# A change to a kernel

A Trainium2 kernel in raw Bass. Each change is traced through the code before it is run; then its result is given, and at the end why.

## The inputs

From the reference program:

~~~python
D_MODEL = 1024
BATCH = 1
SEQ = 512
DEPTH = 2
N_MEM = 256
NORM_EPS = 1e-6
ROPE_THETA = 500000.0
HEAD_DIM = 64
ROT_DIM = HEAD_DIM // 4
BLOCK = 128
LRU_WIDTH = D_MODEL
LRU_HEADS = 4
LRU_HEAD_DIM = LRU_WIDTH // LRU_HEADS
CONV_WIDTH = 4
LRU_C = 8.0
B_HEADS = 8
B_WIDTH = B_HEADS * HEAD_DIM
DILATED_PATTERN = ((128, 1), (512, 4), (2048, 16))
C_HEADS = 16
C_KV_HEADS = 2
C_WINDOW = 128
C_Q_WIDTH = C_HEADS * HEAD_DIM
C_KV_WIDTH = C_KV_HEADS * HEAD_DIM
C_QKV = C_Q_WIDTH + 2 * C_KV_WIDTH
XA_HEADS = 4
XA_HEAD_DIM = 128
XA_WIDTH = XA_HEADS * XA_HEAD_DIM
D_FF = -(-8 * D_MODEL // (3 * 256)) * 256
AB_IN = 2 * LRU_WIDTH + 3 * B_WIDTH
AB_SPLITS = (LRU_WIDTH, 2 * LRU_WIDTH, 2 * LRU_WIDTH + B_WIDTH, 2 * LRU_WIDTH + 2 * B_WIDTH)
AB_OUT = LRU_WIDTH + B_WIDTH
N_EVEN = (DEPTH + 1) // 2
N_ODD = DEPTH // 2
NEG = -1e30
kernel_name = "hybrid_rglru_dilated_swa_sink_block"
~~~

The reference program's inputs, by name, type and shape:

~~~text
x: float32 [1, 512, 1024]
mem: float32 [1, 256, 1024]
mix_norm: float32 [2, 1024]
ab_w_in: float32 [1, 1024, 3584]
lru_conv_w: float32 [1, 4, 1024]
lru_conv_b: float32 [1, 1024]
lru_wa: float32 [1, 4, 256, 256]
lru_ba: float32 [1, 4, 256]
lru_wx: float32 [1, 4, 256, 256]
lru_bx: float32 [1, 4, 256]
lru_lambda: float32 [1, 1024]
ab_w_out: float32 [1, 1536, 1024]
c_w_qkv: float32 [1, 1024, 1280]
c_b_qkv: float32 [1, 1280]
c_sinks: float32 [1, 16]
c_w_out: float32 [1, 1024, 1024]
c_b_out: float32 [1, 1024]
xa_norm: float32 [2, 1024]
xa_mem_norm: float32 [2, 1024]
xa_wq: float32 [2, 1024, 512]
xa_wkv: float32 [2, 1024, 1024]
xa_wo: float32 [2, 512, 1024]
ffn_norm: float32 [2, 1024]
ffn_w_gate_up: float32 [2, 1024, 5632]
ffn_w_down: float32 [2, 2816, 1024]
final_norm: float32 [1024]
~~~

## The kernel

This version passes the check below. Parts that the changes do not touch are left out, as marked.

~~~python
import concourse.bass as bass
from concourse import mybir
from contextlib import ExitStack
F32 = mybir.dt.float32
F32R = mybir.dt.float32r
ALU = mybir.AluOpType
ACT = mybir.ActivationFunctionType
AX = mybir.AxisListType
P = 128
T = 512
D = 1024
DB = D // P
TB = T // P
M = 256
MB = M // P
LRU_HEADS = 4
B_HEADS = 8
C_HEADS = 16
HD = 64
XH = 4
D_FF = 2816
# ... lines 22 to 25 left out
BANK = 512
SLOTS = 4
CHUNK = (12, 10)
# ... lines 29 to 69 left out
def xattn_plan():
    return dict(scores=[(i, 0, M, M * i) for i in range(TB)], reduces=[(0, TB, M)], probs=[(M * i, M) for i in range(TB)],
                turns=[(M * i + P * j, BANK * j + P * i) for j in range(MB) for i in range(TB)],
                t_width=MB * BANK, values=[(j, BANK * j, 0, T, j == 0) for j in range(MB)], width=TB * M)
# ... lines 74 to 87 left out
def trunk(nc, x, mem, w_in, w_gates, w_out0, w_qkv, w_out1, xa_wq, xa_wkv, xa_wo, w_gate_up, w_down,
          vectors, gains, mask0, mask1, rope_cos, rope_sin, identity, out):
    ctx = ExitStack()
    with ctx:
        base = 16512
        top = [base]
        def at(name, shape, dt, offset):
            return nc.alloc_sbuf_tensor_at(name, shape, dt, offset=offset)
# ... lines 96 to 100 left out
        z_raw, z_wh = zone(SLOTS * 4096), zone(SLOTS * 4096)
        z_fh, z_fl = zone(4 * CHUNK[0] * T), zone(4 * CHUNK[0] * T)
        z_x, z_y = zone(4 * DB * T), zone(4 * DB * T)
        z_q, z_k, z_v = zone(8192), zone(8192), zone(8192)
        z_mk, z_mv = zone(4096), zone(4096)
# ... lines 106 to 116 left out
        mem_hi = [at("mem_hi0", [P, DB, M], F32R, z_y), f_hi[:, 8:12, :].rearrange("p a (b n) -> p (a b) n", n=M)]
        mem_lo = [at("mem_lo0", [P, DB, M], F32R, z_y + 8192), f_lo[:, 8:12, :].rearrange("p a (b n) -> p (a b) n", n=M)]
        xc = at("xc", [P, DB, T], F32, z_x)
        q1 = at("q1", [P, DB, T], F32, z_x)
# ... lines 121 to 123 left out
        rope1 = [at(f"rope1_{i}", [P, T], F32, z_y + 4096 + 2048 * i) for i in range(2)]
        mem_x1 = at("mem_x1", [P, DB, M], F32, z_y + 8192)
        mem_x0 = at("mem_x0", [P, DB, M], F32, z_v)
# ... lines 127 to 132 stand in the diff
        m1 = at("m1", [P, 2 * TB * P], F32, z_k + 4096)
        rope0 = [at(f"rope0_{i}", [P, T], F32, z_fh + 2048 * (8 + i)) for i in range(2)]
        pack0 = [at(f"pack0_{i}", [P, T], F32, o) for i, o in enumerate((z_fh + 2048 * 11, z_fl + 2048 * 8))]
        m0 = at("m0", [P, TB * P], F32, z_fl + 2048 * 11)
        v0 = at("v0", [P, TB, 512], F32, z_v)
        k1_in = at("k1_in", [P, T], F32, z_v)
        v1_t = at("v1_t", [P, T], F32, z_v + 2048)
        v1 = at("v1", [P, TB, P], F32, z_v + 4096)
        mk = at("mk", [P, XH, M], F32, z_mk)
        mv = at("mv", [P, MB, 512], F32, z_mv)
# ... lines 143 to 149 stand in the diff
        acc = at("acc", [P, T], F32, z_const + 4096)
        rstd = at("rstd", [P, T], F32, z_const + 6144)
        ident = at("ident", [P, P], F32, z_const + 8192)
# ... lines 153 to 155 left out
        small = at("small", [P, 8 * 8], F32, z_small)
# ... lines 157 to 165 left out
        ps = ctx.enter_context(nc.psum_tensor("ps", [P, 8, BANK], F32))
        flat = ps[:, :, :].rearrange("p b n -> p (b n)")
        def bank(group, m):
            return (group % 2) * 4 + m
        def sem(name):
            return ctx.enter_context(nc.semaphore(name))
        def v(name, m=0, n=1):
            return vec[:, COL[name] + m:COL[name] + m + n]
        s_ident, s_vec, s_rope, s_mask = [sem(n) for n in ("s_ident", "s_vec", "s_rope", "s_mask")]
# ... lines 175 to 207 left out
        s_qkv1, s_qkv1b, s_q1_done = sem("s_qkv1"), sem("s_qkv1_biased"), sem("s_q1_done")
        s_pack, s_spread = [sem(f"s_pack{i}") for i in range(3)], [sem(f"s_spread{i}") for i in range(3)]
        s_rot = sem("s_packs_rotated")
# ... lines 211 to 217 stand in the diff
        ATTN = {}
        for name in ("xattn0", "xattn1"):
            a = dict(name=name, heads=XH, **xattn_plan())
            a["bank"] = lambda i, g=GROUP0[name]: (i + 4 * (g % 2)) % 8
# ... lines 222 to 229 stand in the diff
            ATTN[name] = a
        mx = dict(name="mixer", **mixer_plan())
        mx_bank = lambda i, g=GROUP0["mixer"]: (i + 4 * (g % 2)) % 8
        mx["s_banks"], mx["k_banks"] = [mx_bank(0), mx_bank(1)], [mx_bank(2), mx_bank(3)]
        mx["t_banks"], mx["o_banks"] = [mx_bank(4), mx_bank(5)], [mx_bank(6), mx_bank(7)]
        wide = 4 * mx["width"]
        early = [z_fh, z_fh + wide, z_fh + 2 * wide, z_fl]
        mx["prob"] = [at(f"prob_mixer{n}", [P, mx["width"]], F32, o)
                      for n, o in enumerate(early + early[:2] + [z_zh + 4 * wide, z_zh + 5 * wide])]
        early = [z_fl + wide, z_fl + 2 * wide]
        mx["prob_t"] = [at(f"prob_t_mixer{n}", [P, mx["width"]], F32, o)
                        for n, o in enumerate(early + early + [z_zh + wide * i for i in range(4)])]
        assert 3 * wide <= 4 * DB * T and z_zh + 6 * wide <= z_raw
# ... lines 243 to 256 left out
        wn = dict(name="window", **window_plan())
# ... lines 258 to 262 left out
        homes = early + [z_zh + wide * (n % 6) for n in range(C_HEADS - 6)]
        wn["prob"] = [at(f"prob_window{n}", [P, wn["width"]], F32, o) for n, o in enumerate(homes)]
        homes = [z_q, z_q + wide, z_mv]
# ... lines 266 to 287 left out
        def _(sp):
            def load_x(i):
                src = x[2 * P * i:2 * P * (i + 1), :].rearrange("(a p) n -> p a n", p=P)
                sp.dma_start(h[:, 2 * i:2 * i + 2, :], src).then_inc(s_x[i], 16)
            seen = [0]
            def unit(u, parts):
# ... lines 294 to 297 left out
                for lo, hi, src in parts:
                    sp.dma_start(raw[:, u_static % SLOTS, :, lo:hi], src).then_inc(s_raw[u_static % SLOTS], 32 // len(parts))
# ... lines 300 to 351 left out
            for i in range(Y_UNITS):
                src = w_in[4 * P * (i % 2):4 * P * (i % 2 + 1), D + 256 * (i // 2):D + 256 * (i // 2) + 256]
                src = src.rearrange("(a p) n -> p a n", p=P)
# ... lines 355 to 357 left out
            for l in (0, 1):
                if l:
# ... lines 360 to 362 left out
                    for j in range(2):
                        src = w_qkv[4 * P * j:4 * P * (j + 1), D:D + 256].rearrange("(a p) n -> p a n", p=P)
                        unit(UNIT0["qkv_kv"] + j, [(0, 256, src[:, 0:2, :]), (256, 512, src[:, 2:4, :])])
                    for i in range(Q_UNITS):
                        src = w_qkv[4 * P * (i % 2):4 * P * (i % 2 + 1), 512 + 256 * (i // 2):512 + 256 * (i // 2) + 256]
                        src = src.rearrange("(a p) n -> p a n", p=P)
# ... lines 369 to 378 left out
                if l == 0:
                    sp.wait_ge(ATTN["xattn0"]["s_filler"], MB)
                    sp.dma_start(mem_x1[:], mem.rearrange("(a p) n -> p a n", p=P)).then_inc(s_mem, 16)
                else:
                    sp.wait_ge(ATTN["xattn1"]["s_filler"], MB)
                    sp.dma_start(gain[:], gains).then_inc(s_vec, 16)
# ... lines 385 to 387 left out
            for t in range(TB):
                for half in range(2):
                    c = slice(half * BANK, (half + 1) * BANK)
                    sp.wait_ge(s_fin_o[half], t + 1)
# ... lines 392 to 394 left out
        def _(pool):
# ... lines 396 to 420 left out
            def high_part(u, slot):
                pool.wait_ge(s_raw[slot], (u - slot + SLOTS) * (32 // SLOTS))
                pool.sem_inc(s_begun, 1)
                pool.tensor_scalar(w_hi[:, slot], raw[:, slot], 1.0, 1.0, ALU.mult, ALU.mult).then_inc(s_hi, 1)
# ... lines 425 to 479 left out
        def _(pe):
# ... lines 481 to 487 left out
            def group(g_static, g, u0_static, u0, units, rhs, done, n=T, before=None, hook=None, first=0, last=None,
                      attention_told=False, only=False, hook_at=None):
                for j in range(first, units if last is None else last):
# ... lines 491 to 497 left out
                    half = (u0_static + j) % SLOTS
# ... lines 499 to 534 left out
            def ahead(name, units, rhs, done, ready, told=True):
                g0, u0 = GROUP0[name], UNIT0[name]
                return lambda j: group(g0, g0, u0, u0, units, rhs, done, before=ready, first=j, last=j + 1,
                                       attention_told=told)
            def norm_sum(norm, g):
# ... lines 540 to 547 left out
                pe.matmul(ps[:, bank(g, 3), :], ones[:], acc[:], start=True, stop=True).then_inc(s_sum, 1)
            def memory_sum(norm, g):
                pe.wait_ge(s_ms, 5)
                pe.wait_ge(s_free[g % 2], free_needed(g))
                pe.matmul(ps[:, bank(g, 2), 0:M], ones[:], mem_rstd[:], start=True, stop=True)
                for t in range(MB):
                    ins = pe.matmul(ps[:, bank(g, 3), t:t + 1], mem_rstd[:, t * P:(t + 1) * P], ones[:, 0:1],
                                    start=True, stop=True)
                ins.then_inc(s_mem_sum, 1)
            def z(k):
                return z_hi[:, k, :], z_lo[:, k, :]
            def f(k):
# ... lines 560 to 578 stand in the diff
                    if n >= 1:
                        pe.wait_ge(a["s_pt"], 2 * n)
                    t0 = a["bank"](4) * BANK
                    for src, dst in a["turns"]:
                        ins = pe.transpose(flat[:, t0 + dst:t0 + dst + P], a["prob"][n % 3][:, src:src + P], ident[:])
                        if n == 2 and (src, dst) == a["turns"][0]:
                            ins.then_inc(s_used, 1)
# ... lines 586 to 599 stand in the diff
                pe.wait_ge(s_free[(g + 1) % 2], free_needed(g + 1))
                fill(0)
                scores(2)
                fill(1)
# ... lines 604 to 615 stand in the diff
            def memory_keys(l, units, halves=(0, 1)):
                a, u0 = (mx, UNIT0["mixer"] + Y_UNITS) if l == 0 else (wn, UNIT0["window"] + Q_UNITS)
                for j in units:
                    pe.wait_ge(s_ml, DB * l + 2 * j + 2)
                    pe.wait_ge(s_lo, u0 + j + 1)
                    half = (u0 + j) % SLOTS
                    for m in [2 * e + i for e in halves for i in range(2)]:
                        o = ps[:, a["k_banks"][m // 2], (m % 2) * M:(m % 2 + 1) * M]
                        for kk in range(2):
                            k = 2 * j + kk
                            mh, ml = mem_hi[l][:, k, :], mem_lo[l][:, k, :]
                            whi, wlo = w_hi[:, half, kk, P * m:P * (m + 1)], w_lo[:, half, kk, P * m:P * (m + 1)]
                            ins = pe.matmul(o, whi, mh, start=k == 0 and m % 2 == 0, stop=False, skip_group_check=True)
                            if m == 0 and kk == 0:
                                ins.then_inc(s_used, 1)
                            pe.matmul(o, whi, ml, start=False, stop=False, skip_group_check=True)
# ... lines 632 to 643 stand in the diff
                        mh, ml = mem_h[:, k, t * P:(t + 1) * P], mem_l[:, k, t * P:(t + 1) * P]
                        ins = pe.matmul(o, mh, w_hi[:, half, kk, :], start=k == 0, stop=False)
                        if j and t == 0 and kk == 0:
                            ins.then_inc(s_used, 1)
                        pe.matmul(o, mh, w_lo[:, half, kk, :], start=False, stop=False)
                        ins = pe.matmul(o, ml, w_hi[:, half, kk, :], start=False, stop=k == DB - 1)
                    if j == 3:
                        ins.then_inc(a["s_filler"], 1)
# ... lines 652 to 698 left out
            def mixer_turns(p, e, c):
# ... lines 700 to 711 left out
                ins.then_inc(mx["s_turned"], 1)
# ... lines 713 to 764 left out
            for l in (0, 1):
                if l:
# ... lines 767 to 770 left out
                    for j in range(2):
                        pe.wait_ge(s_lo, u0 + j + 1)
                        half = (u0 + j) % SLOTS
# ... lines 774 to 781 left out
                    def window_scores(p, c):
# ... lines 783 to 785 left out
                        x_ = 2 * p + c
                        if x_:
                            pe.wait_ge(wn["s_max"], 2 * x_)
# ... lines 789 to 797 left out
                    def window_turns(p, e, c):
# ... lines 799 to 809 left out
                        ins.then_inc(wn["s_turned"], 1)
# ... lines 811 to 912 left out
                    out1_unit(3)
                    stage("out1", 4, f, s_done["out1"], out1[4], first=4)
# ... lines 915 to 923 stand in the diff
                          norm=f"ffn{l}" if c == 0 else None)
                    tiles = D_FF // P * l + sum(CHUNK[:c])
                    if (l, c) != (1, 1):
                        stage(f"down{l}{c}", CHUNK[c] // 2, f, s_done[f"down{l}{c}"],
                              ready=lambda k: pe.wait_ge(s_ff_lo, tiles + k + 1))
            last_g, last_u, last_units = GROUP0["down11"], UNIT0["down11"], CHUNK[1] // 2
            def turn_residual(half):
                pe.wait_ge(s_free[(last_g + half) % 2], free_needed(last_g + half))
                for t in range(TB):
                    for m in range(4):
                        pe.matmul(ps[:, bank(last_g + half, t), P * m:P * (m + 1)], h[:, 4 * half + m, P * t:P * (t + 1)],
                                  ident[:], start=m == 0, stop=False, is_transpose=True, skip_group_check=True)
            def rows_of_unit(half, j, t):
# ... lines 937 to 950 left out
                if j == last_units - 1:
                    ins.then_inc(s_rows[half], 1)
# ... lines 953 to 964 left out
        def _(dve):
# ... lines 966 to 968 left out
            def low_part(u, u_static):
                slot = u_static % SLOTS
                dve.wait_ge(s_hi, u + 1)
                dve.tensor_tensor(w_lo[:, slot], raw[:, slot], w_hi[:, slot].bitcast(F32), ALU.subtract).then_inc(s_lo, 1)
# ... lines 973 to 976 left out
            def residual(norm, done, bias=None, group0=0, norm_next=True, units=()):
                turn = split_turns(*units) if done else {}
                def low(m):
                    dve.wait_ge(s_zh, NORM[norm] * DB + m + 1)
                    dve.scalar_tensor_tensor(z_lo[:, m, :], h[:, m, :], v(f"g_{norm}", m), z_hi[:, m, :].bitcast(F32),
                                             ALU.mult, ALU.subtract).then_inc(s_zl, 1)
# ... lines 983 to 1035 left out
            def memory_one_over_rms():
                dve.wait_ge(s_ms, 7)
                link(dve.reciprocal(mem_rstd[:], mem_rstd[:]))
                link(dve.reciprocal(small[:, 0:2], small[:, 2:4]))
            def memory_low(l, tiles=range(DB)):
                for m in tiles:
                    dve.wait_ge(s_mh, DB * l + m + 1)
                    dve.scalar_tensor_tensor(mem_lo[l][:, m, :], (mem_x0, mem_x1)[l][:, m, :], v(f"g_mem{l}", m),
                                             mem_hi[l][:, m, :].bitcast(F32), ALU.mult, ALU.subtract).then_inc(s_ml, 1)
            def keys_scaled(a):
                for n in range(XH):
# ... lines 1047 to 1062 stand in the diff
                    dve.wait_ge(a["s_scores"], n + 1)
                    s0 = BANK * (a["bank"](0) + 2 * (n % 2))
                    (c, k, w), = a["reduces"]
                    link(dve.tensor_reduce(st[:, 0, 0:TB], flat[:, s0 + c:s0 + c + k * w].rearrange("p (k w) -> p k w", w=w),
                                           AX.X, ALU.max, negate=True))
                    dve.tensor_scalar(st[:, 1, 0:TB], st[:, 0, 0:TB], a["scale"], None, ALU.mult).then_inc(a["s_max"], 1)
                def denominator(n):
                    st = stat[:, n % 3]
# ... lines 1071 to 1082 stand in the diff
                denominator(1)
                maxima(2)
                low_to(u0 + 4)
                turned(0)
# ... lines 1087 to 1100 stand in the diff
                output(a, 3, 3)
                dve.wait_ge(a["s_o_lo"], XH)
                dve.nop().then_inc(s_free[(GROUP0[a["name"]] + 1) % 2], 4)
# ... lines 1104 to 1107 left out
            lam, S = v("lam", 0, DB), [small[:, 8 * i:8 * i + 8] for i in range(8)]
            link(dve.scalar_tensor_tensor(S[1], lam, -1.0, lam, ALU.mult, ALU.max))
            link(dve.tensor_scalar(S[1], S[1], -1.0, None, ALU.mult))
# ... lines 1111 to 1125 left out
            def conv_low(m):
                dve.wait_ge(s_xch, m + 1)
                dve.tensor_tensor(f_lo[:, m, :], xc[:, m, :], f_hi[:, m, :].bitcast(F32), ALU.subtract).then_inc(s_xcl, 1)
# ... lines 1129 to 1148 left out
            def gated(m):
                dve.wait_ge(s_gate, m + 1)
                dve.tensor_tensor(xc[:, m, :], gate_i[:, m % 2, :], xc[:, m, :], ALU.mult).then_inc(s_gx, 1)
            def softplus():
# ... lines 1153 to 1165 left out
                dve.tensor_scalar(S[6], S[6], -LRU_C, None, ALU.mult).then_inc(s_sp, 1)
# ... lines 1167 to 1176 left out
            def decay(m):
                dve.wait_ge(s_at, m + 1)
                dve.scalar_tensor_tensor(lru_r[:, m, :], lru_d[:, m % 4, :], 1.0, lru_r[:, m, :], ALU.add,
                                         ALU.mult).then_inc(s_lq, 1)
# ... lines 1181 to 1184 left out
            def y_tile(m):
# ... lines 1186 to 1188 left out
                dve.tensor_tensor(y_in[:, m % 2, :], ps[:, mx["k_banks"][m % 2], :], rstd[:], ALU.mult).then_inc(s_y, 1)
            def rec(m):
                dve.wait_ge(s_yg, m + 1)
                dve.tensor_tensor(xc[:, m, :], xc[:, m, :], y_in[:, m % 2, :], ALU.mult).then_inc(s_rec, 1)
            def rec_low(m):
                dve.wait_ge(s_rech, m + 1)
                dve.tensor_tensor(f_lo[:, m, :], xc[:, m, :], f_hi[:, m, :].bitcast(F32), ALU.subtract).then_inc(s_recl, 1)
# ... lines 1196 to 1213 left out
            def mixer_maxima(s):
                p, c = divmod(s, 3)
                if p == 2 and c == 0:
                    dve.wait_ge(mx["s_turned"], 6)
# ... lines 1218 to 1229 left out
            def mixer_copied(p, e, c):
                n = 2 * p + e
                dve.wait_ge(mx["s_turned"], 3 * n + c + 1)
# ... lines 1233 to 1235 left out
                dve.tensor_copy(mx["prob_t"][n][:, c0:c0 + w],
                                ps[:, mx["t_banks"][(3 * n + c) % 2], 0:w]).then_inc(mx["s_pt_dve"], 1)
            for s in range(STEPS + 6):
# ... lines 1239 to 1249 left out
                if s == STEPS:
                    keys_scaled(mx)
                    dve.wait_ge(mx["s_filled"], XH)
# ... lines 1253 to 1269 left out
            for l in (0, 1):
                if l:
# ... lines 1272 to 1283 left out
                    def window_maxima(p, c):
                        st = stat0[:, p % 3]
                        if c == 0 and p >= 6:
                            dve.wait_ge(wn["s_turned"], 4 * (p - 2))
# ... lines 1288 to 1302 left out
                    def window_copied(p, e):
                        n = 2 * p + e
                        dve.wait_ge(wn["s_turned"], 2 * n + 1)
# ... lines 1306 to 1308 left out
                        dve.tensor_copy(wn["prob_t"][n][:, 0:w], ps[:, wn["t_banks"][0], 0:w]).then_inc(wn["s_pt_dve"], 1)
# ... lines 1310 to 1375 left out
                    dve.wait_ge(wn["s_filled"], XH)
# ... lines 1377 to 1385 left out
                    output(wn, 5, 5)
                    output(wn, 6, 6)
# ... lines 1388 to 1390 left out
                    output(wn, 7, 7)
                    low_to(wn_unit + 13)
                    low_to(wn_unit + 14)
                    dve.wait_ge(wn["s_o_lo"], PAIRS)
                    dve.nop().then_inc(s_free[(GROUP0["window"] + 1) % 2], 4)
# ... lines 1396 to 1405 stand in the diff
                for c in range(2):
                    g0 = GROUP0[f"up{l}{c}"]
# ... lines 1408 to 1410 left out
                    def ff_group(i, s, g_static):
                        n = n0 + 2 * i + s
                        b0 = (g_static % 2) * 4
                        def low_next(r):
                            low_part(up0 + 6 + r + 4 * s + 8 * i, up0 + 6 + r + 4 * s)
                        for p in range(2):
                            dve.wait_ge(s_ff, 4 * n + p + 1)
                            dve.tensor_tensor(ff_g[:, p, :], ps[:, b0 + p, :], rstd[:], ALU.mult).then_inc(s_ff_gate, 1)
                        low_next(0)
                        for p in range(2):
                            dve.wait_ge(s_ff, 4 * n + p + 3)
                            dve.tensor_tensor(ff_u[:, p, :], ps[:, b0 + 2 + p, :], rstd[:], ALU.mult).then_inc(s_ff_up, 1)
# ... lines 1423 to 1426 left out
                        for p in range(2):
                            dve.wait_ge(s_ff_silu, 2 * n + p + 1)
                            dve.tensor_tensor(ff_u[:, p, :], ff_g[:, p, :], ff_u[:, p, :], ALU.mult).then_inc(s_ff_prod, 1)
                        for p in range(2):
                            tile = bass.ds(4 * i + (2 * s + p), 1)
                            dve.wait_ge(s_ff_hi, 2 * n + p + 1)
                            dve.tensor_tensor(f_lo[:, tile, :], ff_u[:, p:p + 1, :], f_hi[:, tile, :].bitcast(F32),
                                              ALU.subtract).then_inc(s_ff_lo, 1)
# ... lines 1435 to 1452 left out
            for t in range(TB):
                dve.wait_ge(s_sq, len(NORMS) * DB + t + 1)
                dve.tensor_tensor(y_out[:, t, 0:BANK], ps[:, bank(last_g, t), :], gain[:, 0:BANK], ALU.mult).then_inc(s_gained, 1)
            low_to(last_u + 8)
            dve.tensor_scalar(small[:, 8:12], small[:, 0:4], 1.0 / D, EPS, ALU.mult, ALU.add).then_inc(s_mean, 1)
            low_to(last_u + 10)
            for t in range(TB):
                dve.wait_ge(s_rms, len(NORMS) + t + 1)
                dve.reciprocal(small[:, 16 + t:17 + t], small[:, 12 + t:13 + t]).then_inc(s_rstd, 1)
                dve.wait_ge(s_rstd, len(NORMS) + t + 1)
                dve.scalar_tensor_tensor(y_out[:, t, BANK:], ps[:, bank(last_g + 1, t), :], small[:, 16 + t:17 + t],
                                         gain[:, BANK:], ALU.mult, ALU.mult).then_inc(s_fin_o[1], 1)
        @block.scalar
        def _(act):
            def residual(norm):
# ... lines 1468 to 1483 left out
                if norm == "mix0":
                    act.wait_ge(s_tok_sum, 1)
                    act.activation(rms_tok[:, 0:TB], ps[:, bank(GROUP0["in_x"] + 1, 2), 0:TB], ACT.Sqrt, bias=v("eps"),
                                   scale=1.0 / D).then_inc(s_tok_rms, 1)
                act.activation(sq[:, 0, :], ps[:, rms_bank[norm], :], ACT.Sqrt, bias=v("eps"),
                               scale=1.0 / D).then_inc(s_rms, 1)
# ... lines 1490 to 1498 left out
            def memory_root():
                act.wait_ge(s_mem_sum, 1)
                b = bank(GROUP0["gates"], 2)
                act.activation(mem_rstd[:], ps[:, b, 0:M], ACT.Sqrt, bias=v("eps"), scale=1.0 / D).then_inc(s_ms, 1)
                act.activation(small[:, 2:4], ps[:, b + 1, 0:MB], ACT.Sqrt, bias=v("eps"), scale=1.0 / D).then_inc(s_ms, 1)
# ... lines 1504 to 1506 left out
                    act.activation(mem_hi[l][:, m, :], (mem_x0, mem_x1)[l][:, m, :], ACT.Identity,
                                   scale=v(f"g_mem{l}", m)).then_inc(s_mh, 1)
# ... lines 1509 to 1515 stand in the diff
                    if n >= 3:
                        act.wait_ge(a["s_turned"], n - 2)
                    s0 = BANK * (a["bank"](0) + 2 * (n % 2))
                    for i, (c, w) in enumerate(a["probs"]):
                        ins = act.activation(a["prob"][n % 3][:, c:c + w], flat[:, s0 + c:s0 + c + w], ACT.Exp,
                                             bias=st[:, 1, i:i + 1], scale=a["scale"], accum_out=st[:, 2, i:i + 1])
                    ins.then_inc(a["s_exp"], 1)
                    act.wait_ge(a["s_exp"], n + 1)
                    act.nop().then_inc(a["s_read"], 1)
                def turned(n):
# ... lines 1526 to 1544 stand in the diff
            act.dma_start(ident[:], identity).then_inc(s_ident, 16)
            act.wait_ge(s_const, 1)
            act.activation(root[:], ones[:, 0:1], ACT.Sqrt)
# ... lines 1548 to 1550 left out
            for m0_ in (0, 4):
                for i in range(5):
# ... lines 1553 to 1557 left out
                    if i >= 1:
                        act.wait_ge(s_xc, m)
                        act.activation(f_hi[:, m - 1, :], xc[:, m - 1, :], ACT.Copy).then_inc(s_xch, 1)
            memory_root()
            act.wait_ge(s_sp_e, 1)
            act.activation(small[:, 16:24], small[:, 8:16], ACT.Exp).then_inc(s_sp_e, 1)
            def qk_gathered(i, x_):
                for t in range(4):
                    act.wait_ge(s_qk, 4 * i + t + 1)
                    act.dma_start(pack0[i][32 * t:32 * t + 32, :], x_[HD - ROT:HD + ROT, t, :]).then_inc(s_pack[i], 16)
            def qk_spread(i, x_):
                act.wait_ge(s_rot, i + 1)
                for t in range(4):
                    act.dma_start(x_[HD - ROT:HD + ROT, t, :], pack0[i][32 * t:32 * t + 32, :]).then_inc(s_spread[i], 16)
            qk_gathered(0, q0)
            for hd in range(LRU_HEADS):
                g = GROUP0["gates"] + hd
                act.wait_ge(s_done["gates"], 4 * (hd + 1))
                for p in range(2):
                    m = 2 * hd + p
                    act.activation(lru_r[:, m, :], ps[:, bank(g, p), :], ACT.Sigmoid, bias=v("ba", m)).then_inc(s_act, 1)
                    if m >= 2:
                        act.wait_ge(s_gx, m - 1)
                    act.activation(gate_i[:, p, :], ps[:, bank(g, 2 + p), :], ACT.Sigmoid, bias=v("bx", m)).then_inc(s_gate, 1)
# ... lines 1582 to 1587 left out
            for m in range(DB):
# ... lines 1589 to 1592 left out
                act.activation(lru_r[:, m, :], lru_r[:, m, :], ACT.Tanh, scale=small[:, 56:64][:, m:m + 1]).then_inc(s_at, 1)
# ... lines 1594 to 1609 left out
            def rec_high(m):
                act.wait_ge(s_rec, m + 1)
                act.activation(f_hi[:, m, :], xc[:, m, :], ACT.Copy).then_inc(s_rech, 1)
# ... lines 1613 to 1621 left out
            def mixer_copied(p, e, c):
                n = 2 * p + e
                act.wait_ge(mx["s_turned"], 3 * n + c + 1)
# ... lines 1625 to 1629 left out
                act.activation(mx["prob_t"][n][:, c0:c0 + w], ps[:, mx["t_banks"][(3 * n + c) % 2], 0:w],
                               ACT.Copy).then_inc(mx["s_pt_act"], 1)
            for s in range(STEPS + 5):
# ... lines 1633 to 1642 left out
                if s == STEPS:
                    act.wait_ge(mx["s_turned"], 18)
# ... lines 1645 to 1647 left out
            for l in (0, 1):
                if l:
                    def bias(t, n, x_):
                        act.wait_ge(s_qkv1, n)
                        act.activation(x_, x_, ACT.Identity, bias=v("b_qkv", t)).then_inc(s_qkv1b, 1)
# ... lines 1653 to 1679 left out
                    def window_copied(p, e):
                        n = 2 * p + e
                        act.wait_ge(wn["s_turned"], 2 * n + 2)
# ... lines 1683 to 1685 left out
                        act.activation(wn["prob_t"][n][:, c0:c0 + w], ps[:, wn["t_banks"][1], 0:w],
                                       ACT.Copy).then_inc(wn["s_pt_act"], 1)
# ... lines 1688 to 1703 left out
                    act.activation(v1[:, :, :].rearrange("p a n -> p (a n)"), ps[:, wn["t_banks"][0], :],
                                   ACT.Copy).then_inc(s_v1, 1)
# ... lines 1706 to 1739 left out
                    output(wn, 4, 4)
# ... lines 1741 to 1744 left out
                    output(wn, 5, 5)
                    window_exps(7, 1)
                    window_copied(6, 1)
                    window_copied(7, 0)
                    output(wn, 6, 6)
# ... lines 1750 to 1756 stand in the diff
                    def ff_group(i, s):
                        n = n0 + 2 * i + s
# ... lines 1759 to 1761 left out
                        for p in range(2):
                            act.wait_ge(s_ff_prod, 2 * n + p + 1)
                            act.activation(f_hi[:, bass.ds(4 * i + (2 * s + p), 1), :], ff_u[:, p:p + 1, :],
                                           ACT.Copy).then_inc(s_ff_hi, 1)
# ... lines 1766 to 1775 left out
            def row_squares(half, t):
                act.wait_ge(s_rows[half], t + 1)
                n = TB * half + t
                act.activation(row_sq[:, n, :], ps[:, bank(last_g + half, t), :], ACT.Square,
                               accum_out=small[:, n:n + 1]).then_inc(s_sq, 1)
# ... lines 1781 to 1784 left out
            for t in range(TB):
                row_squares(1, t)
                act.wait_ge(s_sq, len(NORMS) * DB + TB + t + 1)
                act.activation(small[:, 12 + t:13 + t], small[:, TB + t:TB + t + 1], ACT.Sqrt, bias=small[:, 8 + t:9 + t],
                               scale=1.0 / D).then_inc(s_rms, 1)
                act.wait_ge(s_gained, t + 1)
                act.wait_ge(s_rstd, len(NORMS) + t + 1)
                act.activation(y_out[:, t, 0:BANK], y_out[:, t, 0:BANK], ACT.Copy,
                               scale=small[:, 16 + t:17 + t]).then_inc(s_fin_o[0], 1)
# ... lines 1794 to 1846 left out
~~~

## The check

Each version is built for the chip and then run in the instruction-level simulator with its race detector on. The run must end, and the outputs must be finite and agree with the reference within bounds. A version can fail by a data race, a semaphore race, a deadlock, NaN or inf, wrong values, a read of memory that it has not written, or a refusal by the build. The simulator fills memory that was never written with NaN and refuses most reads of bytes that still belong to an earlier tile. The race detector takes semaphore waits and drains, with what follows from them, as order. Queue order serves between TensorE's matmuls and transposes, except in the row-tile case below; on another engine it does not order a compute instruction's write after an earlier compute instruction's read, whatever the distance. It also counts as data races, when nothing orders them, two engines on one PSUM bank and 32-partition quadrant, reads included; two matmuls from different row tiles of one tiling mode into one bank and quadrant; and two Pool instructions in which different Q7 cores both read or both write the same 16 partitions, the cores being counted from each operand's start partition. A wait on an engine's compute instruction covers its earlier compute instructions. Most reads of SBUF or PSUM bytes last written under another tensor's name are refused, padding included.

## Change 1, to the kernel above

~~~diff
--- before.py
+++ after.py
@@ -127,6 +127,9 @@
         mem_sq = at("mem_sq", [P, DB, M], F32, z_y + 8192)
         q0 = at("q0", [P, 4, T], F32, z_q)
         qx = at("qx", [P, 4, T], F32, z_q)
+        qx_hi, qx_lo = at("qx_hi", [P, 4, T], F32R, z_v), at("qx_lo", [P, 4, T], F32R, z_q)
+        mk_hi, mk_lo = at("mk_hi", [P, XH, M], F32R, z_k), at("mk_lo", [P, XH, M], F32R, z_mk)
+        mv_hi, mv_lo = at("mv_hi", [P, MB, 512], F32R, z_k + 4096), at("mv_lo", [P, MB, 512], F32R, z_mv)
         xpad = [at(f"xpad{i}", [P, T + CONV], F32, z_k + 2080 * i) for i in range(2)]
         k0 = at("k0", [P, 4, T], F32, z_k)
         k1 = at("k1", [P, 2, T], F32, z_k)
@@ -143,7 +146,7 @@
         gate_i = at("gate_i", [P, 2, T], F32, z_mk)
         lru_d = at("lru_d", [P, 4, T], F32, z_mk)
         y_in = at("y_in", [P, 2, T], F32, z_mv)
-        gain = at("gain", [P, D], F32, z_x)
+        gain = at("gain", [P, D], F32, z_x + 8192)
         row_sq = at("row_sq", [P, 2 * TB, BANK], F32, z_zh)
         y_out = at("y_out", [P, TB, D], F32, z_zl)
         sq = at("sq", [P, 2, T], F32, z_const)
@@ -211,7 +214,8 @@
         s_v1p, s_v1 = sem("s_v1_turned"), sem("s_v1")
         s_ms, s_mem_sum = sem("s_mem_rms"), sem("s_mem_sum")
         s_mh, s_ml = sem("s_mem_hi"), sem("s_mem_lo")
-        s_xq = sem("s_xq")
+        s_xq, s_xh, s_xl = sem("s_xq"), sem("s_cross_hi"), sem("s_cross_lo")
+        s_pth = sem("s_prob_turned_hi")
         s_rows, s_fin_o = [sem("s_rows_left"), sem("s_rows_right")], [sem("s_final_left"), sem("s_final_right")]
         s_gained, s_mean = sem("s_left_gained"), sem("s_left_mean")
         s_out = sem("s_out")
@@ -222,8 +226,10 @@
             a["o_banks"], a["scale"] = [a["bank"](i) for i in (6, 7)], P ** -0.5
             a["prob"] = [at(f"prob_{name}{i}", [P, a["width"]], F32, z_zh + 4 * a["width"] * i) for i in range(3)]
             z_turned = z_zh + 12 * a["width"]
-            a["prob_t"] = [at(f"prob_t_{name}{i}", [P, a["t_width"]], F32, z_turned + 4 * a["t_width"] * i) for i in range(3)]
-            assert z_turned + 12 * a["t_width"] <= z_raw
+            homes = [z_turned, z_turned + 8 * a["t_width"], z_x]
+            a["prob_th"] = [at(f"prob_th_{name}{i}", [P, a["t_width"]], F32R, o) for i, o in enumerate(homes)]
+            a["prob_tl"] = [at(f"prob_tl_{name}{i}", [P, a["t_width"]], F32R, o + 4 * a["t_width"]) for i, o in enumerate(homes)]
+            assert z_turned + 16 * a["t_width"] <= z_raw
             for s in ("scores", "max", "read", "exp", "rden", "prob", "turned", "pt", "head", "o_hi", "o_lo",
                       "filler", "filled"):
                 a["s_" + s] = sem(f"s_{name}_{s}")
@@ -560,19 +566,25 @@
                 return f_hi[:, k, :], f_lo[:, k, :]
             def z_ready(norm):
                 return lambda k: pe.wait_ge(s_zl, NORM[norm] * DB + k + 1)
-            def attention(a, q, key, value, ready, fill, next_unit):
+            def attention(a, l, fill, next_unit):
                 g = GROUP0[a["name"]]
                 pe.wait_ge(s_free[g % 2], free_needed(g))
                 def scores(n):
-                    ready(n)
+                    if n == 0:
+                        pe.wait_ge(s_xl, 8 * l + 2)
+                    pe.wait_ge(s_xl, 8 * l + 2 + n + 1)
                     if n >= 2:
                         pe.wait_ge(a["s_read"], n - 1)
                     b0 = BANK * (a["bank"](0) + 2 * (n % 2))
                     for i, k0_, nk, c in a["scores"]:
-                        ins = pe.matmul(flat[:, b0 + c:b0 + c + nk], q(n)[:, i * P:(i + 1) * P],
-                                        key(n)[:, k0_:k0_ + nk], start=True, stop=True)
+                        o = flat[:, b0 + c:b0 + c + nk]
+                        qh, ql = qx_hi[:, n, i * P:(i + 1) * P], qx_lo[:, n, i * P:(i + 1) * P]
+                        kh, kl = mk_hi[:, n, k0_:k0_ + nk], mk_lo[:, n, k0_:k0_ + nk]
+                        ins = pe.matmul(o, qh, kh, start=True, stop=False)
                         if n == 0 and i == 0:
                             ins.then_inc(s_used, 1)
+                        pe.matmul(o, qh, kl, start=False, stop=False)
+                        ins = pe.matmul(o, ql, kh, start=False, stop=True)
                     ins.then_inc(a["s_scores"], 1)
                 def turns(n):
                     pe.wait_ge(a["s_prob"], n + 1)
@@ -586,14 +598,17 @@
                     ins.then_inc(a["s_turned"], 1)
                 def values(n):
                     pe.wait_ge(a["s_pt"], 2 * (n + 1))
-                    if n == 0:
-                        pe.wait_ge(a["s_filled"], 2)
                     if n >= 2:
                         pe.wait_ge(a["s_o_lo"], n - 1)
                     last = len(a["values"]) - 1
                     for x_, (j, src, q0_, nq, start) in enumerate(a["values"]):
-                        ins = pe.matmul(ps[:, a["o_banks"][n % 2], q0_:q0_ + nq], value(n, j),
-                                        a["prob_t"][n % 3][:, src:src + nq], start=start, stop=x_ == last)
+                        if n == 0:
+                            pe.wait_ge(s_xl, 8 * l + 6 + j + 1)
+                        o, c = ps[:, a["o_banks"][n % 2], q0_:q0_ + nq], slice(P * n, P * (n + 1))
+                        th, tl = a["prob_th"][n % 3][:, src:src + nq], a["prob_tl"][n % 3][:, src:src + nq]
+                        pe.matmul(o, mv_hi[:, j, c], th, start=start, stop=False)
+                        pe.matmul(o, mv_hi[:, j, c], tl, start=False, stop=False)
+                        ins = pe.matmul(o, mv_lo[:, j, c], th, start=False, stop=x_ == last)
                     ins.then_inc(a["s_head"], 1)
                 scores(0)
                 scores(1)
@@ -604,12 +619,13 @@
                 turns(0)
                 scores(3)
                 fill(2)
+                fill(3, (0,))
                 turns(1)
-                fill(3)
+                fill(3, (1,))
                 turns(2)
                 values(0)
+                turns(3)
                 values(1)
-                turns(3)
                 values(2)
                 next_unit(0)
                 values(3)
@@ -632,12 +648,12 @@
                             ins = pe.matmul(o, wlo, mh, start=False, stop=k == DB - 1, skip_group_check=True)
                         if j == 3 and m % 2:
                             ins.then_inc(a["s_filler"], 1)
-            def memory_values(l, j):
+            def memory_values(l, j, tiles=range(MB)):
                 a, u0 = ATTN[f"xattn{l}"], UNIT0[f"xattn{l}"]
                 mem_h, mem_l = mem_hi[l], mem_lo[l]
                 pe.wait_ge(s_lo, u0 + j + 1)
                 half = (u0 + j) % SLOTS
-                for t in range(MB):
+                for t in tiles:
                     o = ps[:, a["o_banks"][t], :]
                     for kk in range(2):
                         k = 2 * j + kk
@@ -915,9 +931,7 @@
                 stage(f"xq{l}", 4, z, s_done[f"xq{l}"], ready=z_ready(f"xa{l}"), norm=f"xa{l}")
                 ax = ATTN[f"xattn{l}"]
                 xo = (f"xo{l}", 2, f, s_done[f"xo{l}"], lambda k: pe.wait_ge(ax["s_o_lo"], k + 1))
-                attention(ax, lambda n: qx[:, n, :], lambda n: mk[:, n, :],
-                          lambda n, j: mv[:, j, P * n:P * (n + 1)], lambda n: pe.wait_ge(s_xq, XH * l + n + 1),
-                          lambda j: memory_values(l, j), ahead(*xo))
+                attention(ax, l, lambda j, tiles=range(MB): memory_values(l, j, tiles), ahead(*xo))
                 stage(*xo, first=1)
                 for c in range(2):
                     stage(f"up{l}{c}", 4, z, s_ff, ready=z_ready(f"ffn{l}") if c == 0 else None,
@@ -1047,16 +1061,26 @@
                     dve.wait_ge(a["s_filler"], n // 2 + 1)
                     dve.tensor_tensor(mk[:, n, :], ps[:, a["k_banks"][n // 2], (n % 2) * M:(n % 2 + 1) * M], mem_rstd[:],
                                       ALU.mult).then_inc(a["s_filled"], 1)
-            def values_scaled(a):
-                for t in range(MB):
-                    dve.wait_ge(a["s_filler"], t + 1)
-                    dve.tensor_scalar(mv[:, t, :], ps[:, a["o_banks"][t], :], small[:, t:t + 1], None,
-                                      ALU.mult).then_inc(a["s_filled"], 1)
+            def keys_low(l):
+                for b in range(2):
+                    dve.wait_ge(s_xh, 8 * l + b + 1)
+                    dve.tensor_tensor(mk_lo[:, 2 * b:2 * b + 2, :], mk[:, 2 * b:2 * b + 2, :],
+                                      mk_hi[:, 2 * b:2 * b + 2, :].bitcast(F32), ALU.subtract).then_inc(s_xl, 1)
+            def values_scaled(a, t):
+                dve.wait_ge(a["s_filler"], t + 1)
+                dve.tensor_scalar(mv[:, t, :], ps[:, a["o_banks"][t], :], small[:, t:t + 1], None,
+                                  ALU.mult).then_inc(a["s_filled"], 1)
+            def values_low(l, t):
+                dve.wait_ge(s_xh, 8 * l + 6 + t + 1)
+                dve.tensor_tensor(mv_lo[:, t, :], mv[:, t, :], mv_hi[:, t, :].bitcast(F32), ALU.subtract).then_inc(s_xl, 1)
+            def query_low(l, t):
+                dve.wait_ge(s_xh, 8 * l + 2 + t + 1)
+                dve.tensor_tensor(qx_lo[:, t, :], qx[:, t, :], qx_hi[:, t, :].bitcast(F32), ALU.subtract).then_inc(s_xl, 1)
             def output(a, tile, k):
                 dve.wait_ge(a["s_o_hi"], tile + 1)
                 dve.tensor_tensor(f_lo[:, k, :], ps[:, a["o_banks"][tile % 2], :], f_hi[:, k, :].bitcast(F32),
                                   ALU.subtract).then_inc(a["s_o_lo"], 1)
-            def attention(a):
+            def attention(a, l):
                 u0 = UNIT0[a["name"]]
                 def maxima(n):
                     st = stat[:, n % 3]
@@ -1071,12 +1095,15 @@
                     dve.wait_ge(a["s_exp"], n + 1)
                     dve.reciprocal(st[:, 4, 0:TB], st[:, 2, 0:TB]).then_inc(a["s_rden"], 1)
                 def turned(n):
-                    dve.wait_ge(a["s_turned"], n + 1)
                     if n >= 3:
                         dve.wait_ge(a["s_head"], n - 2)
-                    t0 = a["bank"](4) * BANK
-                    dve.tensor_copy(a["prob_t"][n % 3][:, BANK:], flat[:, t0 + BANK:t0 + 2 * BANK]).then_inc(a["s_pt"], 1)
+                    for half in range(2):
+                        dve.wait_ge(s_pth, 2 * XH * l + 2 * n + half + 1)
+                        c, t0 = slice(BANK * half, BANK * (half + 1)), (a["bank"](4) + half) * BANK
+                        dve.tensor_tensor(a["prob_tl"][n % 3][:, c], flat[:, t0:t0 + BANK],
+                                          a["prob_th"][n % 3][:, c].bitcast(F32), ALU.subtract).then_inc(a["s_pt"], 1)
                 maxima(0)
+                query_low(l, 3)
                 maxima(1)
                 low_to(u0 + 3)
                 denominator(0)
@@ -1087,14 +1114,17 @@
                 denominator(2)
                 maxima(3)
                 low_to(u0 + 5)
+                values_scaled(a, 0)
                 turned(1)
+                values_low(l, 0)
                 denominator(3)
-                values_scaled(a)
+                values_scaled(a, 1)
+                values_low(l, 1)
                 turned(2)
+                output(a, 0, 0)
                 low_to(u0 + 6)
-                output(a, 0, 0)
+                turned(3)
                 output(a, 1, 1)
-                turned(3)
                 low_to(u0 + 7)
                 output(a, 2, 2)
                 low_to(u0 + 8)
@@ -1396,10 +1426,13 @@
                     residual("xa1", s_done["out1"], bias="b_out", group0=GROUP0["out1"],
                              units=(UNIT0["out1"] + 4, UNIT0["xq1"]))
                 one_over_rms(f"xa{l}")
+                keys_low(l)
                 for t in range(4):
                     scaled(qx[:, t, :], GROUP0[f"xq{l}"], t, s_done[f"xq{l}"], t + 1)
                     dve.nop().then_inc(s_xq, 1)
-                attention(ATTN[f"xattn{l}"])
+                    if t:
+                        query_low(l, t - 1)
+                attention(ATTN[f"xattn{l}"], l)
                 residual(f"ffn{l}", s_done[f"xo{l}"], group0=GROUP0[f"xo{l}"],
                          units=(UNIT0[f"xo{l}"] + 2, UNIT0[f"up{l}0"]))
                 one_over_rms(f"ffn{l}")
@@ -1509,7 +1542,7 @@
             def output(a, tile, k):
                 act.wait_ge(a["s_head"], tile + 1)
                 act.activation(f_hi[:, k, :], ps[:, a["o_banks"][tile % 2], :], ACT.Copy).then_inc(a["s_o_hi"], 1)
-            def attention(a):
+            def attention(a, l):
                 def exps(n):
                     st = stat[:, n % 3]
                     act.wait_ge(a["s_max"], n + 1)
@@ -1526,19 +1559,33 @@
                     act.wait_ge(a["s_turned"], n + 1)
                     if n >= 3:
                         act.wait_ge(a["s_head"], n - 2)
-                    t0 = a["bank"](4) * BANK
-                    act.activation(a["prob_t"][n % 3][:, 0:BANK], flat[:, t0:t0 + BANK], ACT.Copy).then_inc(a["s_pt"], 1)
+                    for half in range(2):
+                        t0 = (a["bank"](4) + half) * BANK
+                        act.activation(a["prob_th"][n % 3][:, BANK * half:BANK * (half + 1)], flat[:, t0:t0 + BANK],
+                                       ACT.Copy).then_inc(s_pth, 1)
+                def values_high(t):
+                    act.wait_ge(a["s_filled"], t + 1)
+                    act.activation(mv_hi[:, t, :], mv[:, t, :], ACT.Copy).then_inc(s_xh, 1)
+                act.wait_ge((mx, wn)[l]["s_filled"], XH)
+                for b in range(2):
+                    act.activation(mk_hi[:, 2 * b:2 * b + 2, :].rearrange("p a n -> p (a n)"),
+                                   mk[:, 2 * b:2 * b + 2, :].rearrange("p a n -> p (a n)"), ACT.Copy).then_inc(s_xh, 1)
+                for t in range(4):
+                    act.wait_ge(s_xq, XH * l + t + 1)
+                    act.activation(qx_hi[:, t, :], qx[:, t, :], ACT.Copy).then_inc(s_xh, 1)
                 exps(0)
                 exps(1)
                 exps(2)
                 turned(0)
                 exps(3)
                 act.nop().then_inc(s_free[GROUP0[a["name"]] % 2], 4)
+                values_high(0)
                 turned(1)
+                values_high(1)
                 turned(2)
                 output(a, 0, 0)
+                turned(3)
                 output(a, 1, 1)
-                turned(3)
                 output(a, 2, 2)
                 output(a, 3, 3)
             act.dma_start(vec[:], vectors).then_inc(s_vec, 16)
@@ -1750,7 +1797,7 @@
                     window_copied(7, 1)
                     output(wn, 7, 7)
                     residual("xa1")
-                attention(ATTN[f"xattn{l}"])
+                attention(ATTN[f"xattn{l}"], l)
                 residual(f"ffn{l}")
                 for c in range(2):
                     n0 = (D_FF // P * l + sum(CHUNK[:c])) // 2
~~~

### Trace

1. Hunks in diff order.
- New tensors: qx_hi (z_v), qx_lo (z_q), mk_hi (z_k), mk_lo (z_mk), mv_hi (z_k+4096), mv_lo (z_mv).
- gain moves to z_x+8192.
- New semaphores: s_xh, s_xl, s_pth.
- prob_t splits into prob_th and prob_tl, three pairs, the last at z_x.
- PE scores and values become three F32R products. fill(3) splits by tile, and turns(3) moves ahead of values(1).
- memory_values takes `tiles`.
- DVE gains keys_low, query_low and values_low, a per-tile values_scaled, and a subtracting turned.
- ACT gains the high parts, and turned now covers both halves.
- Call sites pass `l`.

2. Sizes. qx_hi is 4·512·4 = 8192 bytes, exactly z_v. mk_hi is 4·256·4 = 4096 and mv_hi is 2·512·4 = 4096, which fill z_k. t_width is 1024, so each th or tl takes 4096 bytes. Pair 0 sits at z_zh+12288, pair 1 at z_zh+20480, and pair 1 ends at z_zh+28672. The zone lines are left out, but the assert would pass on that. Pair 2 covers z_x to z_x+8192, and gain covers z_x+8192 to z_x+12288, inside 16384.

3. Does the s_xl count match? The DVE increments per layer are two from keys_low, four from query_low and two from values_low, so 8. For l=0, `scores(0)` waits for 2 and then 3, and scores(3) waits for 6. Values wait for 7 and 8. For l=1 these become 10, 11, 14, 15 and 16. The order of increments is keys, queries 0, 1, 2 (in the t loop), query 3 (after maxima(0)), then values. maxima(0) needs only scores(0), which needs 3, and that is already reached. The s_xh order on ACT is the same: keys 1-2, queries 3-6, values 7-8. DVE waits `8 * l + 2 + t + 1` and `8 * l + 6 + t + 1` agree with it. Each semaphore has one incrementing engine.

4. In-place low parts: can qx_lo[t] be written while qx[t] is being read? query_low(t) waits for ACT's qx_hi[t], whose instruction is the only other reader. ACT itself waits for s_xq, which is raised after `scaled`. PE no longer reads qx; it reads qx_lo and qx_hi under their own names, behind s_xl. DVE is behind s_xh, so ACT's write of qx_hi reaches PE transitively. keys_low b=0 writes heads 0-1 while ACT may read heads 2-3, which are disjoint. mv follows the same pattern per tile.
tensor_tensor has no two-port mode according to the Trainium skill's VectorE page, so an exact overlap raises no split-half hazard.

5. Accumulation bits. Scores put i=0 in columns 0-255 and i=1 in 256-511 of one bank. Each group runs start, middle, stop before the next start. The Trainium skill's PSUM page says that first_mm clears bits and not data, so the finished i=0 survives. In values, j=0 starts and the other five matmuls accumulate, the last one carrying stop. memory_values(3,(0,)) and (3,(1,)) touch o_banks 0 and 1 separately. `a["s_filler"]` is inside the t loop, so it is raised once per call and still totals MB.

6. Removed wait: `pe.wait_ge(a["s_filled"], 2)`. values(0) starts in o_bank 0, which DVE's values_scaled(0) reads. The new wait s_xl ≥ 8l+7 comes from values_low(0), which waits on ACT's values_high(0), which waits on s_filled ≥ 1. That closes bank 0. values(1) starts bank 1 after the j=1 wait for 8l+8, which closes it likewise. DVE reading bank 0 while PE runs fill(3,(1,)) into bank 1 involves different banks.

7. The turned banks. ACT copies half 0 and then half 1, with s_pth at 8l+2n+1 and +2. DVE takes half 0 after the first, while ACT is on the other bank. s_pt rises by two per head, now all from DVE. turns(n) waits for 2n, which covers DVE's reads, and through s_pth ACT's too. values(n) waits for 2(n+1), which covers both tl halves and th. Reuse at n=3 of pair 0 waits for s_head ≥ 1 on both engines.

8. Weight slots. s_used is raised in fill(1), fill(2) and fill(3,(0,)) at t == 0, and at the first transpose of turns(2). Does fill(3,(1,)) read its slot after release? The release of unit 3 is at turns(2), which PE issues after it, and scores(0) still releases the preceding unit through its first matmul. The count per attention is unchanged.

9. Deadlock walk.
- PE: scores 0,1; fill 0; scores 2; fill 1; turns 0; scores 3; fill 2; fill(3,0); turns 1; fill(3,1); turns 2; values 0; turns 3; values 1; values 2; next unit; values 3.
- DVE reaches values_scaled(0) after low_to(u0+5). That needs pool's unit u0+4, released at fill(1), which is past. fill(3,0) needs s_lo u0+4, given before turned(0).
- ACT values_high(0) then needs s_filled 1, which is available. turned(1) needs turns 1, whose s_pt 2 came from turned(0).
- DVE values_low(0), denominator(3) and values_scaled(1) follow. The last needs fill(3,1), which is issued right after turns 1 and has no DVE wait outstanding.
- turns 2 needs s_pt 4, which turned(1) gave. values 0 needs s_xl 8, from values_low(1) before turned(2).
- turns 3 needs s_pt 6 from turned(2), and ACT turned(2) needs only turns 2.
- DVE output(0) waits for ACT output(0) and s_head 1. DVE turned(3) needs ACT turned(3), which comes after its output(0). values 2 needs s_o_lo 1, and values 3 needs 2, from output(1). No cycle appears.
- Pool's attention order is left out, but turns(3) still precedes next_unit(0), and no release that pool needs moved behind another.

10. Head of the block: keys_low makes DVE wait for ACT. ACT reaches its attention after residual(), whose root DVE already used in one_over_rms. ACT waits for mixer or window s_filled ≥ 4, raised by keys_scaled earlier on DVE. ACT waits for s_xq 1, from scaled(0), before DVE waits for the third s_xh. DVE issues scaled(1) first. This progresses.

11. Old contents. At layer 0, z_k held k0 and z_v held v0, both read by PE in the mixer. ACT gets here after residual xa0, which depends on out0. z_x held xc, last used before out0 is done. At layer 1, k1, m1, v1 and q1 are window data, finished before out1 is done. The prob_t extension into z_zl overwrites z_lo, read by the xq stage. ACT writes there after turns(0), later in PE order. The next norm's writes follow the xo products, after all values.

12. Does the m1 DMA, into z_k+4096, land on mv_hi during xattn0? Its issue line is left out. If it sits at the start of `if l:`, it follows the slot-limited down01 loads, behind xattn0's values. Does ff_g or ff_u lie at z_x+8192, where gain must survive ffn1? Their addresses are left out. Neither can be shown as a fault.

13. Operand rules. F32R halves are written by ACT Copy or DVE subtract to F32R, the form already used for f_hi and f_lo. Each DVE subtract reads at most one PSUM tensor. Dropping low·low leaves an error far below that of a single rounded product.

14. Weighing. No printed line shows a fault. The riskiest new access is values(0) restarting the filler bank without s_filled, closed by `pe.wait_ge(s_xl, 8 * l + 6 + j + 1)`. What remains is the new home of gain and the m1 load time, both resting on unseen lines. The forecast is that the version passes.

Verdict before the run: it passes the check (chance of passing: 79 in 100).

### Result

The version passed the check. It also gave the right result on a Trainium2 chip.

## Why change 1 passed

A near version failed with a data race:

~~~text
RaceCondition: Single-core race (core 0)
WRITE(prob_th_xattn12_131) without proper synchronization with prior op WRITE(gain_99) that updates s_vec to 32, but this WRITE only waited on s_vec >= 16. The prior op is SDMA packets on HWDGE queue of SP (qSPDynamicHW) engines 0,1,2,3,4,5,6,7,8,9,10,11,12,13,14,15 (#240 on engine 0).
Prior Instruction I-604 :  SP DMACopy wait:S[s_xattn1_filler]>=2 out=[dt.float32@gain_99_set:[[1024, 128], [1, 1024]]] in=[dt.float32@in_gains_set:[[1024, 128], [1, 1024]]] queue=qSPDynamicHW mode=Copy oob_is_err=True cce_op=AluOpType.bypass single_packet=False ant_dge_precooked=True  update:S[s_vec]+=16
[cut]
~~~

From that version to this one:

~~~diff
--- before.py
+++ after.py
@@ -147,5 +147,5 @@
         lru_d = at("lru_d", [P, 4, T], F32, z_mk)
         y_in = at("y_in", [P, 2, T], F32, z_mv)
-        gain = at("gain", [P, D], F32, z_x)
+        gain = at("gain", [P, D], F32, z_x + 8192)
         row_sq = at("row_sq", [P, 2 * TB, BANK], F32, z_zh)
         y_out = at("y_out", [P, TB, D], F32, z_zl)
~~~

The easiest place to break is the third probability pair. `homes = [z_turned, z_turned + 8 * a["t_width"], z_x]` puts `prob_th` of head 2 at z_x to z_x+4096 and `prob_tl` at z_x+4096 to z_x+8192. SP loads `gain` as soon as `sp.wait_ge(ATTN["xattn1"]["s_filler"], MB)` passes. PE raises that count in `fill(3, (1,))`, before `turns(2)`, so the DMA can still be in flight when ACT's `turned(2)` writes head 2's high part. ACT waits for `s_turned` there, and nothing printed makes it wait for the gain load.

With `gain` at z_x, its 4096 bytes are exactly those of `prob_th_xattn12`. The message names this pair: the write of prob_th against DMACopy I-604, which takes `s_vec` to 32 while the writer had only waited for 16. `gain = at("gain", [P, D], F32, z_x + 8192)` moves it to z_x+8192 to z_x+12288, inside the 16384-byte zone and clear of both halves, so no order between the two is needed.

The rule, that a DMA's write is ordered by its full completion count, is in the message and on the Trainium skill's DMA page. The kernel before the change kept `gain` at z_x safely because all three `prob_t` buffers lay above `z_turned`, outside z_x.

The trace in hindsight. The forecast was right. Step 2 decided it: "Pair 2 covers z_x to z_x+8192, and gain covers z_x+8192 to z_x+12288" recounts correctly and is what separates this version from the racing one. It did not say that the gain DMA is unordered against head 2's write, and step 14 named another access as the riskiest. Steps 2, 9, 11 and 12 rested partly on left-out lines: the zone span, pool's order, last uses in z_x, the m1 load and the homes of `ff_g` and `ff_u`. The pass settles the doubts about m1 and gain's new home for the simulator's race detector.

To carry over. When a change places a new buffer in a reused zone, list every tensor in that zone that a DMA fills on an early semaphore, and compare byte ranges with the new writes, since the load may still be in flight.
